# A change to a kernel

A Trainium2 kernel in Tile for eight cores. Each change is traced through the code before it is run; then its result is given, and at the end why.

## The inputs

From the reference program:

~~~python
D_MODEL = 1024
BATCH = 1
SEQ = 1024
DEPTH = 1
MIX_WIDTH = D_MODEL
ATTN_WIDTH = MIX_WIDTH // 2
CONV_WIDTH = MIX_WIDTH - ATTN_WIDTH
DIFF_HEAD_DIM = 64
V_HEAD_DIM = 2 * DIFF_HEAD_DIM
N_ATTN_HEADS = ATTN_WIDTH // V_HEAD_DIM
CONV_KERNEL = 31
FFN_HIDDEN = ((-(-8 * D_MODEL // 3) + 255) // 256) * 256
PLE_DIM = 256
Q_BLOCK = 128
IN_COLS = 3 * ATTN_WIDTH + 2 * CONV_WIDTH
EPS = 1e-6
kernel_name = "hybrid_diffattn_conformer_conv_block"
_drawn_inputs = setup_float32
def setup_float32(seed: int = 0) -> dict:
    key = jax.random.key(0)
    ks = jax.random.split(key, 24)
    f32 = jnp.float32
    def nrm(k, shape, scale):
        return jax.random.normal(k, shape, f32) * scale
    def gain(k, shape):
        return 1.0 + 0.05 * jax.random.normal(k, shape, f32)
    L = DEPTH
    return {
        "x": nrm(ks[0], (BATCH, SEQ, D_MODEL), 1.0),
        "p": nrm(ks[1], (DEPTH, BATCH, SEQ, PLE_DIM), 1.0),
        "attn_norm": gain(ks[2], (L, D_MODEL)),
        "w_in": nrm(ks[3], (L, D_MODEL, IN_COLS), D_MODEL ** -0.5),
        "q_norm": gain(ks[4], (L, DIFF_HEAD_DIM)),
        "k_norm": gain(ks[5], (L, DIFF_HEAD_DIM)),
        "lambda_q1": nrm(ks[6], (L, DIFF_HEAD_DIM), 0.1),
        "lambda_k1": nrm(ks[7], (L, DIFF_HEAD_DIM), 0.1),
        "lambda_q2": nrm(ks[8], (L, DIFF_HEAD_DIM), 0.1),
        "lambda_k2": nrm(ks[9], (L, DIFF_HEAD_DIM), 0.1),
        "head_norm": gain(ks[10], (L, V_HEAD_DIM)),
        "conv_w": nrm(ks[11], (L, CONV_KERNEL, CONV_WIDTH), CONV_KERNEL ** -0.5),
        "conv_b": nrm(ks[12], (L, CONV_WIDTH), 0.02),
        "conv_ln_g": gain(ks[13], (L, CONV_WIDTH)),
        "conv_ln_b": nrm(ks[14], (L, CONV_WIDTH), 0.02),
        "w_out": nrm(ks[15], (L, MIX_WIDTH, D_MODEL), MIX_WIDTH ** -0.5),
        "ffn_norm": gain(ks[16], (L, D_MODEL)),
        "w_gate": nrm(ks[17], (L, D_MODEL, FFN_HIDDEN), D_MODEL ** -0.5),
        "w_up": nrm(ks[18], (L, D_MODEL, FFN_HIDDEN), D_MODEL ** -0.5),
        "w_down": nrm(ks[19], (L, FFN_HIDDEN, D_MODEL), FFN_HIDDEN ** -0.5),
        "ple_norm": gain(ks[20], (L, D_MODEL)),
        "w_ple_gate": nrm(ks[21], (L, D_MODEL, D_MODEL), D_MODEL ** -0.5),
        "w_ple_proj": nrm(ks[22], (L, PLE_DIM, D_MODEL), PLE_DIM ** -0.5),
    }
def setup_float32(seed=0):
    import zlib
    import numpy as np
    out = dict(_drawn_inputs(seed))
    spreads = {}
    factors = {'lambda_q1': 184.04,
     'lambda_k2': 200.0,
     'conv_b': 4.334,
     'conv_ln_g': 2.72,
     'conv_ln_b': 7.948,
     'ple_norm': 26.15,
     'q_norm': 4.344,
     'k_norm': 3.82,
     'head_norm': 2.886,
     'lambda_k1': 8.0,
     'ffn_norm': 2.883}
    for name, (base, spread) in spreads.items():
        noise = np.random.default_rng([zlib.crc32(name.encode()), seed]).standard_normal(out[name].shape)
        drawn = base * np.exp(spread * noise) if base else spread * noise
        out[name] = __import__('jax').numpy.asarray(drawn.astype(out[name].dtype))
    for name, factor in factors.items():
        out[name] = (out[name] * factor).astype(out[name].dtype)
    return out
def setup_inputs():
    return {k: jnp.asarray(v).astype(jnp.bfloat16) for k, v in setup_float32(0).items()}
~~~

## The kernel

This version passes the check below. Parts that the changes do not touch are left out, as marked.

~~~python
import contextlib
import numpy as np
import ml_dtypes
from concourse import bass, mybir
from concourse.libnrt import (
    TRN2_NUM_CORES_PER_NODE,
    PhysicalAddress,
    get_dma_mask_from_physical,
    logical_to_physical_core_id,
)
NODE = TRN2_NUM_CORES_PER_NODE
BF = mybir.dt.bfloat16
F32 = mybir.dt.float32
F16 = mybir.dt.float16
AX = mybir.AxisListType.X
HALF = 1408
NJ = 11
# ... lines 18 to 20 left out
EPS = 1e-6
# ... lines 22 to 41 left out
def kernel(tc, ins, outs):
# ... lines 43 to 45 left out
    out = outs[0]
    b16_np, e16_np, f32_np, per_np = const_tables()
    b16_d = nc.inline_tensor(b16_np, name="b16_c")
    e16_d = nc.inline_tensor(e16_np, name="e16_c")
    f32_d = nc.inline_tensor(f32_np, name="f32_c")
    per_d = nc.inline_tensor(per_np, name="per_c")
    def arms():
        for arm in tc.SwitchCoreId([POOL], n=n_arms):
            tab = T[arm.node_id_4 & 1]
            yield arm, tab, tab.index(arm.pa.phys)
    def send_to(cc, arm, dst_phys, o, i, sem):
        pa = PhysicalAddress.from_phys(dst_phys)
        cc.remote_dma(o, i, remote_sem=sem, pid=pa.pnc, routing_id=pa.rid,
                      dma_engine_mask=get_dma_mask_from_physical(arm.pa.phys, dst_phys))
    def send_partner(cc, o, i, sem):
        for arm, tab, me in arms():
            send_to(cc, arm, tab[me ^ 1], o, i, sem)
    def after(inst, dep):
        if dep is not None:
            tc.add_manual_dep(inst.ins, dep.ins.name, mybir.DependencyInfo(mybir.DependencyClass.Sync, mybir.DependencyReason.DATA), reason="pace")
    x = ins["x"]
    w_in = ins["w_in"]
    with contextlib.ExitStack() as st:
        cp = st.enter_context(tc.sbuf_pool(name="const", bufs=1))
        wp = st.enter_context(tc.sbuf_pool(name="wts", bufs=1))
        sp = st.enter_context(tc.sbuf_pool(name="work", bufs=1))
        sp2 = st.enter_context(tc.sbuf_pool(name="work2", bufs=2))
        ps = st.enter_context(tc.psum_pool(name="ps", bufs=2))
        psw = st.enter_context(tc.psum_pool(name="psw", bufs=1))
        pid = nc.sync.partition_id()
        pid_a = nc.scalar.partition_id()
        pid_p = nc.gpsimd.partition_id()
        hh_s, half_s = nc.sync.snap(pid // 2), nc.sync.snap(pid % 2)
        hh_a = nc.scalar.snap(pid_a // 2)
        hh_p = nc.gpsimd.snap(pid_p // 2)
        xall = sp.tile([128, 4, 1024], BF, name="xall", tag="e1")
        xt = [xall[:, t, :] for t in range(4)]
        wqkv = sp.tile([128, 8, 3, 128], BF, name="wqkv", tag="wqkv")
        wag = sp.tile([128, 2, 8, 128], BF, name="wag", tag="wag")
        def w_cols(hh, s):
            return w_in[0, :, bass.ds(hh * 128 + s * 512, 128)].rearrange("(kt p) c -> p kt c", p=128)
        lam4 = cp.tile([128, 4, 64], BF, name="lam4")
        for i, nm in enumerate(("lambda_q1", "lambda_k1", "lambda_q2", "lambda_k2")):
            nc.scalar.dma_start(out=lam4[:, i, :], in_=ins[nm][0:1, :].broadcast_to([128, 64]))
        for t in range(4):
            nc.sync.dma_start(out=xt[t], in_=x[0, bass.ds(half_s * 512 + t * 128, 128), :])
        for s in (1, 0, 2):
            nc.sync.dma_start(out=wqkv[:, :, s, :], in_=w_cols(hh_s, s))
        e16 = cp.tile([128, 128], F16, name="e16")
        nc.gpsimd.dma_start(out=e16[:], in_=e16_d[:, :])
        gA = cp.tile([128, 8], BF, name="gA")
        nc.gpsimd.dma_start(out=gA[:], in_=ins["attn_norm"][0, :].rearrange("(t c) -> c t", c=128))
        b16 = cp.tile([128, 256], BF, name="b16")
        nc.gpsimd.dma_start(out=b16[:], in_=b16_d[:, :])
        identb, o512 = b16[:, 0:128], b16[:, 128:129]
        cw = cp.tile([31, 128], BF, name="cw")
        nc.gpsimd.dma_start(out=cw[:], in_=ins["conv_w"][0, :, bass.ds(hh_p * 128, 128)])
        per = cp.tile([128, 8], F32, name="per")
        nc.gpsimd.dma_start(out=per[:], in_=per_d[bass.ds(pid_p, 1), :, :].rearrange("o p c -> (o p) c"))
        nslope, a_sl, b_sl, m0, m1 = (per[:, i:i + 1] for i in range(5))
        vec = cp.tile([128, 16], BF, name="vec")
        for m in range(2):
            nc.sync.dma_start(out=vec[64 * m:64 * m + 64, 0:1], in_=ins["q_norm"][0:1, :].rearrange("o c -> c o"))
            nc.sync.dma_start(out=vec[64 * m:64 * m + 64, 1:2], in_=ins["k_norm"][0:1, :].rearrange("o c -> c o"))
        nc.sync.dma_start(out=wag[:, 1], in_=w_cols(hh_s, 4))
        nc.sync.dma_start(out=wag[:, 0], in_=w_cols(hh_s, 3))
        f32c = cp.tile([128, 256], F32, name="f32c")
        nc.sync.dma_start(out=f32c[:], in_=f32_d[:, :])
        identf, onesf = f32c[:, 0:128], f32c[:, 128:256]
        gH = cp.tile([128, 128], BF, name="gH")
        nc.sync.dma_start(out=gH[:], in_=ins["head_norm"][0:1, :].broadcast_to([128, 128]))
        nc.sync.dma_start(out=vec[:, 3:4], in_=ins["conv_b"][0:1, bass.ds(hh_s * 128, 128)].rearrange("o c -> c o"))
        nc.sync.dma_start(out=vec[:, 4:8], in_=ins["conv_ln_g"][0, :].rearrange("(t c) -> c t", c=128))
        nc.sync.dma_start(out=vec[:, 8:12], in_=ins["conv_ln_b"][0, :].rearrange("(t c) -> c t", c=128))
        xr = sp.tile([128, 1024], BF, name="xr")
        pr = sp.tile([128, 256], BF, name="pr")
        for a in range(2):
            nc.sync.dma_start(out=pr[64 * a:64 * a + 64, :], in_=ins["p"][0, 0, bass.ds(pid * 64 + 512 * a, 64), :])
            nc.sync.dma_start(out=xr[64 * a:64 * a + 64, :], in_=x[0, bass.ds(pid * 64 + 512 * a, 64), :])
        wpp = wp.tile([128, 2, 1024], BF, name="wpp")
# ... lines 126 to 132 stand in the diff
        wpg = wp.tile([128, 8, 1024], BF, name="wpg")
        def bulk(gate):
            todo = []
            wo_v = ins["w_out"][0].rearrange("(kt p) d -> p kt d", p=128)
            wpg_v = ins["w_ple_gate"][0].rearrange("(kt p) d -> p kt d", p=128)
            for i in (2, 3, 0, 1):
                todo.append((wo[:, 2 * i:2 * i + 2, :], wo_v[:, 2 * i:2 * i + 2, :]))
            todo.append((gF[:], ins["ffn_norm"][0:1, :].broadcast_to([128, 1024])))
            for j0 in range(0, NJ, 2):
                j1 = min(NJ, j0 + 2)
                for wt, nm in ((wg, "w_gate"), (wu, "w_up")):
                    todo.append((wt[:, :, 128 * j0:128 * j1],
                                 ins[nm][0, :, bass.ds(half_s * HALF + 128 * j0, 128 * (j1 - j0))].rearrange("(kt p) f -> p kt f", p=128)))
# ... lines 146 to 152 stand in the diff
            for o, i in todo:
                d = nc.sync.dma_start(out=o, in_=i)
                after(d, prev[0])
                prev = [prev[1], d]
        def bc(ap, shape, dim):
            return ap.unsqueeze(dim).to_broadcast(shape)
        st.enter_context(tc.manual_schedule(engines={mybir.EngineType.PE, mybir.EngineType.Activation, mybir.EngineType.DVE, POOL}))
        def pow_half(out_, in_, eps):
            nc.gpsimd.tensor_scalar(in_, in_, eps, None, op0=ALU.add)
            nc.gpsimd.tensor_tensor(out=out_, in0=in_, in1=nhalf[:, 0:in_.shape[-1]], op=ALU.pow)
        nhalf = cp.tile([128, 8], F32, name="nhalf")
# ... lines 164 to 172 stand in the diff
        kT = sp.tile([128, 512], F16, name="kT")
        kTp = sp.tile([128, 512], F16, name="kTp")
        qT = sp.tile([128, 512], F16, name="qT")
        vu = sp.tile([128, 544], BF, name="vu")
        vup = sp.tile([128, 544], BF, name="vup")
        gv = cp.tile([128, 16], F32, name="gv")
        cwt = cp.tile([128, 32], BF, name="cwt")
        diag = sp.tile([128, 31, 128], BF, name="diag", tag="e1")
        strip = cp.tile([128, 2, 896], F32, name="strip")
        tps, pqs, qks, rms, sqs = {}, {}, {}, {}, {}
        def A0(t):
            junk = sp2.tile([128, 1024], BF, name="junk", tag="hN")
            ms = sp2.tile([128, 1], F32, name="ms")
            nc.scalar.activation(junk[:], xt[t], ACT.Square, scale=1.0 / 32, accum_out=ms[:])
            rs2 = sp2.tile([128, 1], F32, name="rs2")
            pow_half(rs2[:], ms[:], EPS)
            return rs2
        def A1(t, rs2):
            hb = sp2.tile([128, 1024], F16, name="hb")
            nc.vector.tensor_scalar(hb[:], xt[t], rs2[:], None, op0=ALU.mult)
# ... lines 193 to 200 stand in the diff
            pq = pqs[t - t % 2][:, t % 2, 0:256]
            for k in range(8):
                nc.tensor.matmul(pq, lhsT=hT[:, k, t * 128:(t + 1) * 128], rhs=wqkv[:, k, 0:2].rearrange("p s c -> p (s c)"), start=(k == 0), stop=(k == 7))
            sqs[t] = sp2.tile([128, 4, 64], F32, name="sq")
            nc.scalar.activation(sqs[t][:].rearrange("p a b -> p (a b)"), pq, ACT.Square, scale=0.125)
        def V(t):
            pv = pqs[t - t % 2][:, t % 2, 256:384]
            for k in range(8):
                nc.tensor.matmul(pv, lhsT=hT[:, k, t * 128:(t + 1) * 128], rhs=wqkv[:, k, 2], start=(k == 0), stop=(k == 7))
        def Vc(t):
            nc.scalar.copy(vu[:, t * 128:(t + 1) * 128], pqs[t - t % 2][:, t % 2, 256:384])
        def R(t):
            sm = sp2.tile([128, 4], F32, name="sm")
            nc.vector.reduce_sum(sm[:], sqs[t][:], axis=AX)
            rms[t] = sp2.tile([128, 4], F32, name="rm")
            pow_half(rms[t][:], sm[:], EPS)
        def M(t):
            pq = pqs[t - t % 2][:, t % 2, 0:256]
            qk = sp2.tile([128, 4, 64], F16, name="qk")
            nc.vector.tensor_tensor(qk[:], pq.rearrange("p (a b) -> p a b", a=4), bc(rms[t][:], [128, 4, 64], 2), op=ALU.mult)
            qks[t] = psw.tile([128, 2, 2, 128], F16, name="qkp", tag="w") if t % 2 == 0 else qks[t - 1]
            for i in range(2):
                nc.tensor.transpose(qks[t][:, t % 2, i, :], qk[:, 2 * i:2 * i + 2, :].rearrange("p a b -> p (a b)"), e16[:])
        def X(t):
            nc.scalar.activation(kT[:, t * 128:(t + 1) * 128], qks[t][:, t % 2, 1, :], ACT.Copy, scale=gv[:, 1:2])
            nc.scalar.activation(qT[:, t * 128:(t + 1) * 128], qks[t][:, t % 2, 0, :], ACT.Copy, scale=gv[:, 0:1])
        def diag_taps(t0, t1):
            n = t1 - t0
            nc.gpsimd.tensor_tensor(out=diag[:, t0:t1, :], in0=bc(identb, [128, n, 128], 1), in1=bc(cwt[:, t0:t1], [128, n, 128], 2), op=ALU.mult)
        def diag_act(t0, t1):
            for t in range(t0, t1):
                nc.scalar.activation(diag[:, t, :], identb, ACT.Copy, scale=cwf[:, t:t + 1])
        lp = sp.tile([128, 2, 64], F32, name="lp")
        ls = sp.tile([128, 2], F32, name="ls")
        le = sp.tile([128, 2], F32, name="le")
        lam = cp.tile([128, 8], F32, name="lam")
        cc2 = cp.tile([128, 2], F32, name="cc2")
        epso = cp.tile([128, 1], F32, name="epso")
        U = sp.tile([128, 542], BF, name="U")
        def proj_T(i):
            pt = psw.tile([128, 512], F32, name="pt", tag="mc"[i])
            for k in range(8):
                nc.tensor.matmul(pt[:], lhsT=wag[:, i, k, :], rhs=hT[:, k, :], start=(k == 0), stop=(k == 7))
            return pt
        nc.vector.tensor_tensor(lp[:, 0, :], lam4[:, 0, :], lam4[:, 1, :], op=ALU.mult)
        nc.vector.tensor_tensor(lp[:, 1, :], lam4[:, 2, :], lam4[:, 3, :], op=ALU.mult)
        nc.vector.reduce_sum(ls[:], lp[:], axis=AX)
        nc.scalar.activation(le[:], ls[:], ACT.Exp)
        nc.vector.tensor_tensor(lam[:, 0:1], le[:, 0:1], le[:, 1:2], op=ALU.subtract)
        nc.vector.tensor_scalar(lam[:, 1:2], lam[:, 0:1], 0.8 - 0.6, None, op0=ALU.add)
        nc.vector.scalar_tensor_tensor(lam[:, 2:3], lam[:, 1:2], -1.0, lam[:, 1:2], op0=ALU.mult, op1=ALU.max)
        nc.vector.tensor_scalar(lam[:, 2:3], lam[:, 2:3], 1.0, None, op0=ALU.max)
        nc.vector.reciprocal(cc2[:, 0:1], lam[:, 2:3])
        nc.vector.scalar_tensor_tensor(cc2[:, 1:2], lam[:, 1:2], -1.0, cc2[:, 0:1], op0=ALU.mult, op1=ALU.mult)
# ... lines 255 to 309 stand in the diff
        nc.vector.tensor_copy(vu[:, 512:528], U[:, 15:31])
        nc.vector.tensor_copy(vu[:, 528:544], U[:, 511:527])
        nc.vector.tensor_copy(gv[:, 3:4], vec[:, 3:4])
# ... lines 313 to 325 stand in the diff
        kTs = (kT, kTp)
        vs = (vu, vup)
# ... lines 328 to 334 stand in the diff
            S_ = ps.tile([128, 2, 512], F32, name="S", tag="s")
            for b in range(2):
                nc.tensor.matmul(S_[:, b, :], lhsT=qT[64 * m:64 * m + 64, qt * 128:(qt + 1) * 128],
# ... lines 338 to 347 stand in the diff
            nc.vector.tensor_tensor(rz[:], rz[:], cc2[:], op=ALU.mult)
            D = sp2.tile([128, 2, 128], BF, name="D")
            for m in range(2):
                nc.vector.tensor_scalar(D[:, m, :], identb, rz[:, m:m + 1], None, op0=ALU.mult)
            Ds[qt] = D
        def Wm(qt):
            D = Ds[qt]
            W_ = psw.tile([128, 8, 128], F32, name="W", tag="w")
            for k in range(8):
                for m in range(2):
                    nc.tensor.matmul(W_[:, k, :], lhsT=P8[:, qt % 2, m, k * 128:(k + 1) * 128], rhs=D[:, m, :], start=(m == 0), stop=(m == 1))
# ... lines 359 to 366 stand in the diff
            for k in range(8):
                nc.tensor.matmul(po[:], lhsT=wT[:, k, :], rhs=vs[k // 4][:, (k % 4) * 128:(k % 4 + 1) * 128], start=(k == 0), stop=(k == 7))
            osq = sp2.tile([128, 128], F32, name="osq")
            oss = sp2.tile([128, 1], F32, name="oss")
            nc.scalar.activation(osq[:], po[:], ACT.Square, scale=128 ** -0.5, accum_out=oss[:])
            orss[qt] = sp2.tile([128, 1], F32, name="ors")
            pow_half(orss[qt][:], oss[:], epso[:])
        def O2(qt):
            on = sp2.tile([128, 128], BF, name="on")
            nc.vector.scalar_tensor_tensor(on[:], pos[qt][:], orss[qt][:], gH[:], op0=ALU.mult, op1=ALU.mult)
            pT_ = psw.tile([128, 128], BF, name="poT", tag="m")
            nc.tensor.transpose(pT_[:], on[:], identb)
            nc.scalar.activation(oT[:, 2 * qt:2 * qt + 2, :].rearrange("p a b -> p (a b)"), pT_[:], ACT.Copy, scale=1.0 - (0.8 - 0.6))
        pcs = {}
        def conv(t0, t1):
            if t0 == 0:
                pcs["pc"] = psw.tile([128, 512], F32, name="pc", tag="c")
            pc = pcs["pc"]
            for tap in range(t0, t1):
                nc.tensor.matmul(pc[:], lhsT=diag[:, tap, :], rhs=U[:, tap:tap + 512], start=(tap == 0), stop=(tap == 30))
            if t1 == 31:
# ... lines 388 to 424 stand in the diff
        dab = sp.tile([128, 2, 128], F32, name="dab")
        z = sp.tile([128, 4, 128], F16, name="z", tag="z")
        tz = sp.tile([128, 4, 128], F32, name="tz", tag="tz")
        cT = sp.tile([128, 4, 128], BF, name="cT")
        lnp = {}
        def LN1():
            nc.scalar.activation(ysq[:], y4, ACT.Square)
            pst = psw.tile([128, 2], F32, name="pst", tag="c")
            for i, src in enumerate((y4, ysq)):
                for t in range(4):
                    nc.tensor.matmul(pst[:, i:i + 1], lhsT=src[:, t, :], rhs=o512, start=(t == 0), stop=(t == 3))
            nc.vector.tensor_copy(mv[:, 0:2], pst[:])
            nc.vector.scalar_tensor_tensor(mv[:, 2:3], mv[:, 0:1], -1.0, mv[:, 0:1], op0=ALU.mult, op1=ALU.mult)
            nc.vector.tensor_tensor(mv[:, 3:4], mv[:, 1:2], mv[:, 2:3], op=ALU.add)
            nc.vector.tensor_scalar(mv[:, 3:4], mv[:, 3:4], 0.0, None, op0=ALU.max)
            pow_half(mv[:, 4:5], mv[:, 3:4], EPS)
        def LN2():
            nc.vector.scalar_tensor_tensor(mv[:, 5:6], mv[:, 0:1], -1.0, mv[:, 4:5], op0=ALU.mult, op1=ALU.mult)
            for i in range(2):
                nc.vector.tensor_scalar(dab[:, i, :], identf, mv[:, 4 + i:5 + i], None, op0=ALU.mult)
            pab = lnp["pab"] = psw.tile([128, 2, 128], F32, name="pab", tag="c")
            nc.tensor.matmul(pab[:].rearrange("p a b -> p (a b)"), lhsT=onesf, rhs=dab[:].rearrange("p a b -> p (a b)"), start=True, stop=True)
        def LN3():
            pab = lnp["pab"]
            nc.vector.tensor_tensor(tz[:], y4, bc(pab[:, 0, :], [128, 4, 128], 1), op=ALU.mult)
            nc.vector.tensor_tensor(z[:], tz[:], bc(pab[:, 1, :], [128, 4, 128], 1), op=ALU.add)
            for t in range(4):
                nc.vector.tensor_scalar(z[:, t, :], z[:, t, :], gv[:, 4 + t:5 + t], gv[:, 8 + t:9 + t], op0=ALU.mult, op1=ALU.add)
            nc.scalar.activation(tz[:], z[:], ACT.Tanh)
        def LN4():
            nc.vector.scalar_tensor_tensor(cT[:], tz[:], 1.0, z[:], op0=ALU.add, op1=ALU.mult)
        o4 = oR[:].rearrange("p (t a) f -> p t (a f)", a=2)
        pph = sp.tile([128, 1024], F32, name="pph", tag="wqkv")
        def ple_proj():
            pT_ps = psw.tile([128, 2, 128], BF, name="pT_ps", tag="m")
            for k in range(2):
                nc.tensor.transpose(pT_ps[:, k, :], pr[:, k * 128:(k + 1) * 128], identb)
            pT = sp.tile([128, 2, 128], BF, name="pT")
            nc.vector.tensor_copy(pT[:], pT_ps[:])
            pp = ps.tile([128, 2, 512], F32, name="pp", tag="s")
            for k in range(2):
# ... lines 466 to 478 stand in the diff
        O2(3)
        LN4()
        po1 = psw.tile([128, 2, 512], F32, name="po1", tag="w")
        def w_out(base):
            for t in range(4):
                lh = cT[:, t, :] if base == 4 else o4[:, t, :]
                for n in range(2):
                    nc.tensor.matmul(po1[:, n, :], lhsT=lh, rhs=wo[:, base + t, n * 512:(n + 1) * 512],
                                     start=(base == 4 and t == 0), stop=(base == 0 and t == 3))
# ... lines 488 to 520 stand in the diff
        actT = sp.tile([128, NJ, 2, 128], BF, name="actT", tag="sb8")
        groups = [(0, 1), (2, 3), (4, 5), (6, 7), (8, 9), (10,)]
        gus = {}
        def gate_up(g, rows):
            if g not in gus:
                gus[g] = ps.tile([128, 2, 2, 256], F32, name="gu_ps", tag="s")
            gu = gus[g]
            r0, r1 = rows
            for i, j in enumerate(groups[g]):
                for b, wt in ((0, wg), (1, wu)):
                    for k in range(8):
                        nc.tensor.matmul(gu[:, i, b, 128 * r0:128 * r1], lhsT=wt[:, k, j * 128:(j + 1) * 128], rhs=h2[:, r0:r1, k, :],
                                         start=(k == 0), stop=(k == 7))
        def act(g):
            n = len(groups[g])
            j0 = groups[g][0]
            sl = sp2.tile([128, 2, 256], F32, name="silu", tag="wT")
            nc.scalar.activation(sl[:, 0:n, :], gus[g][:, 0:n, 0, :], ACT.Silu)
            nc.vector.tensor_tensor(actT[:, j0:j0 + n].rearrange("p j a b -> p j (a b)"), gus[g][:, 0:n, 1, :], sl[:, 0:n, :], op=ALU.mult)
        def down(pd, g, r):
            for j in groups[g]:
                for n in range(2):
                    nc.tensor.matmul(pd[n], lhsT=actT[:, j, r, :], rhs=wd[:, j, n * 512:(n + 1) * 512], start=(j == 0), stop=(j == NJ - 1))
        ev = [sp.tile([128, 8, 512], BF, name=f"ev{n}", tag=f"e{n}") for n in range(2)]
        for n in range(2):
            nc.gpsimd.memset(ev[n][:], 0.0)
        gate_up(0, (0, 1))
        gate_up(1, (0, 1))
        gate_up(0, (1, 2))
        act(0)
        gate_up(1, (1, 2))
# ... lines 552 to 564 stand in the diff
        nc.scalar.copy(fdp[:, 0:512], pdp[0])
        nc.vector.tensor_copy(fdp[:, 512:1024], pdp[1])
# ... lines 567 to 598 stand in the diff
~~~

## The check

Each version is built for the chip and then run in the instruction-level simulator with its race detector on. The run must end, and the outputs must be finite and agree with the reference within bounds. A version can fail by a data race, a semaphore race, a deadlock, NaN or inf, wrong values, a read of memory that it has not written, or a refusal by the build. The simulator fills memory that was never written with NaN and refuses most reads of bytes that still belong to an earlier tile. Tile gives a tile its slot at its first write; tiles of one tag take their slots in the order in which the code first writes them, while other ready work may be reordered; a deadlock over slots is found when the kernel is built.

## Change 1, to the kernel above

~~~diff
--- before.py
+++ after.py
@@ -126,7 +126,8 @@
         nc.sync.dma_start(out=wpp[:], in_=ins["w_ple_proj"][0].rearrange("(kt p) d -> p kt d", p=128))
         wo = wp.tile([128, 8, 1024], BF, name="wo")
         gF = cp.tile([128, 1024], BF, name="gF")
-        gP = cp.tile([128, 1024], BF, name="gP")
+        gP = cp.tile([128, 8], BF, name="gP")
+        nc.sync.dma_start(out=gP[:], in_=ins["ple_norm"][0, :].rearrange("(t c) -> c t", c=128))
         wg = wp.tile([128, 8, HALF], BF, name="wg")
         wu = wp.tile([128, 8, HALF], BF, name="wu")
         wd = wp.tile([128, NJ, 1024], BF, name="wd")
@@ -146,7 +147,6 @@
             for j0 in range(0, NJ, 2):
                 j1 = min(NJ, j0 + 2)
                 todo.append((wd[:, j0:j1, :], ins["w_down"][0, bass.ds(half_s * HALF + 128 * j0, 128 * (j1 - j0)), :].rearrange("(j p) d -> p j d", p=128)))
-            todo.append((gP[:], ins["ple_norm"][0:1, :].broadcast_to([128, 1024])))
             for i in range(4):
                 todo.append((wpg[:, 2 * i:2 * i + 2, :], wpg_v[:, 2 * i:2 * i + 2, :]))
             prev = [gate, gate]
@@ -164,9 +164,14 @@
         nc.vector.memset(nhalf[:], -0.5)
         zt = sp.tile([128, 512], BF, name="zt")
         nc.vector.memset(zt[:], 0.0)
-        wps = psw.tile([128, 512], F32, name="wps", tag="w")
-        for i in range(13):
-            nc.tensor.matmul(wps[:], lhsT=zt[:, 0:128], rhs=zt[:], start=True, stop=True)
+        wps = ps.tile([128, 512], F32, name="wps", tag="s")
+        def warm(n):
+            for i in range(n):
+                nc.tensor.matmul(wps[:], lhsT=zt[:, 0:128], rhs=zt[:], start=True, stop=True)
+        def keep(dst, n):
+            for i in range(n):
+                nc.tensor.matmul(dst, lhsT=zt[:, 0:128], rhs=zt[:, 0:dst.shape[-1]], start=False, stop=False)
+        warm(14)
         iot = sp.tile([128, 896], F32, name="iot", tag="x1")
         nc.gpsimd.iota(iot[:], pattern=[[-1, 896]], base=384, channel_multiplier=1, allow_small_or_imprecise_dtypes=True)
         hT = sp.tile([128, 8, 512], F16, name="hT", tag="e0")
@@ -193,8 +198,10 @@
             tps[t] = psw.tile([128, 8, 128], F16, name="tp", tag="mc"[t % 2])
             for k in range(8):
                 nc.tensor.transpose(tps[t][:, k, :], hb[:, k * 128:(k + 1) * 128], e16[:])
-        def Bv(t):
-            nc.vector.tensor_tensor(hT[:, :, t * 128:(t + 1) * 128], tps[t][:], bc(gA[:], [128, 8, 128], 2), op=ALU.mult)
+        def Bv(t, na=0):
+            for k in range(na):
+                nc.scalar.activation(hT[:, k, t * 128:(t + 1) * 128], tps[t][:, k, :], ACT.Copy, scale=gAf[:, k:k + 1])
+            nc.vector.tensor_tensor(hT[:, na:8, t * 128:(t + 1) * 128], tps[t][:, na:8, :], bc(gA[:, na:8], [128, 8 - na, 128], 2), op=ALU.mult)
         def Q(t):
             if t % 2 == 0:
                 pqs[t] = ps.tile([128, 2, 512], F32, name="pq2", tag="s")
@@ -255,55 +262,58 @@
         nc.vector.scalar_tensor_tensor(epso[:], cc2[:, 0:1], EPS, cc2[:, 0:1], op0=ALU.mult, op1=ALU.mult)
         rs0 = A0(0)
         rs1 = A0(1)
+        gAf = cp.tile([128, 8], F32, name="gAf")
+        nc.vector.tensor_copy(gAf[:], gA[:])
         A1(0, rs0)
         rs2_ = A0(2)
+        warm(2)
         A1(1, rs1)
         Bv(0)
         rs3 = A0(3)
+        warm(3)
+        A1(2, rs2_)
+        Bv(1)
+        A1(3, rs3)
+        warm(3)
+        nc.scalar.activation(strip[:, 1, :], iot[:], ACT.Identity, scale=a_sl, bias=b_sl)
+        Q(0)
+        Bv(2, 3)
+        Q(1)
+        Bv(3, 3)
+        R(0)
         cwp = psw.tile([128, 32], BF, name="cwp", tag="w")
         nc.tensor.transpose(cwp[:, 0:31], cw[:], identb[0:31, 0:31])
+        Q(2)
         cwf = cp.tile([128, 32], F32, name="cwf")
         nc.vector.tensor_scalar(cwf[:, 0:31], cwp[:, 0:31], 0.5, None, op0=ALU.mult)
         nc.vector.tensor_copy(cwt[:, 0:31], cwf[:, 0:31])
-        A1(2, rs2_)
-        Q(0)
-        Bv(1)
-        A1(3, rs3)
-        nc.scalar.activation(strip[:, 1, :], iot[:], ACT.Identity, scale=a_sl, bias=b_sl)
-        R(0)
-        Q(1)
-        Bv(2)
-        diag_taps(0, 3)
+        R(1)
         M(0)
-        R(1)
-        Q(2)
         diag_act(22, 25)
-        Bv(3)
+        Q(3)
         nc.vector.tensor_scalar(gv[:, 0:1], vec[:, 0:1], 0.125, None, op0=ALU.mult)
         nc.vector.tensor_copy(gv[:, 1:2], vec[:, 1:2])
-        diag_taps(3, 6)
+        R(2)
         M(1)
-        R(2)
-        Q(3)
         X(0)
-        diag_taps(6, 9)
+        V(0)
+        R(3)
+        M(2)
         X(1)
-        V(0)
         V(1)
-        diag_act(25, 28)
-        M(2)
-        R(3)
         V(2)
+        M(3)
+        X(2)
         V(3)
-        X(2)
+        X(3)
+        diag_taps(0, 6)
         pg = proj_T(1)
-        M(3)
-        X(3)
         tg = sp.tile([128, 512], F32, name="tg", tag="tg")
         nc.scalar.activation(tg[:], pg[:], ACT.Tanh, scale=0.5)
         pa_ = proj_T(0)
         for t in range(4):
             Vc(t)
+        diag_act(25, 31)
         nc.scalar.activation(strip[:, 0, :], iot[:], ACT.Abs)
         nc.scalar.activation(strip[:, 0, :], strip[:, 0, :], ACT.Copy, scale=nslope)
         nc.vector.scalar_tensor_tensor(U[:, 15:527], tg[:], 1.0, pa_[:], op0=ALU.add, op1=ALU.mult)
@@ -313,13 +323,12 @@
         nc.vector.tensor_scalar(gv[:, 4:12], vec[:, 4:12], 0.5, None, op0=ALU.mult)
         with tc.collective(replica_groups=G8, shared_outs=[kTp[:], vup[:]], sems=2, stream="pair") as cc:
             send_partner(cc, kTp[:], kT[:], cc.sems[0])
-            diag_taps(9, 12)
+            diag_taps(6, 12)
             cc.wait_inc(cc.sems[0], 16, acquire=[kTp[:]])
             send_partner(cc, vup[:], vu[:], cc.sems[1])
             diag_taps(12, 17)
             cc.wait_inc(cc.sems[1], 16, acquire=[vup[:]])
         diag_taps(17, 22)
-        diag_act(28, 31)
         oT = sp.tile([128, 8, 64], BF, name="oT")
         sb8 = sp.tile([128, 2, 2, 512], F32, name="sb8", tag="sb8")
         P8 = sp.tile([128, 2, 2, 1024], BF, name="P8", tag="P8")
@@ -328,7 +337,7 @@
         yT = sp.tile([128, 8, 64], BF, name="yT")
         yR = sp.tile([128, 8, 64], BF, name="yR")
         oR = sp.tile([128, 8, 64], BF, name="oR")
-        zzs, Ds, wTs, pos, orss = {}, {}, {}, {}, {}
+        zzs, Ds, wTs, pos, orss, mns = {}, {}, {}, {}, {}, {}
         def S(qt, m):
             if m == 0:
                 zzs[qt] = sp2.tile([128, 2], F32, name="zz")
@@ -338,10 +347,12 @@
                                  rhs=kTs[b][64 * m:64 * m + 64, :], start=True, stop=True)
             off = 384 - 128 * qt
             sb_ = sb8[:, m]
-            mn = sp2.tile([128, 1], F32, name="mn")
+            mn = sp.tile([128, 1], F32, name=f"mn{qt}{m}")
             nc.vector.tensor_tensor_reduce(out=sb_, in0=S_[:], in1=strip[:, :, off:off + 512], scale=-1.0, scalar=3.0e38,
                                            op0=ALU.add, op1=ALU.min, accum_out=mn[:])
-            nc.scalar.activation(P8[:, qt % 2, m, :], sb_.rearrange("p a b -> p (a b)"), ACT.Exp, bias=mn[:], scale=-1.0, accum_out=zzs[qt][:, m:m + 1])
+            mns[qt, m] = mn
+        def X_(qt, m):
+            nc.scalar.activation(P8[:, qt % 2, m, :], sb8[:, m].rearrange("p a b -> p (a b)"), ACT.Exp, bias=mns[qt, m][:], scale=-1.0, accum_out=zzs[qt][:, m:m + 1])
         def W(qt):
             rz = sp2.tile([128, 2], F32, name="rz")
             nc.vector.reciprocal(rz[:], zzs[qt][:])
@@ -359,8 +370,8 @@
             wTs[qt] = (sp2.tile([128, 8, 128], BF, name="wT", tag="wT"), W_)
         def E(qt):
             wT, W_ = wTs[qt]
-            nc.scalar.copy(wT[:, 0:5, :], W_[:, 0:5, :])
-            nc.vector.tensor_copy(wT[:, 5:8, :], W_[:, 5:8, :])
+            nc.scalar.copy(wT[:, 0:4, :], W_[:, 0:4, :])
+            nc.vector.tensor_copy(wT[:, 4:8, :], W_[:, 4:8, :])
         def O1(qt):
             wT, _ = wTs[qt]
             po = pos[qt] = psw.tile([128, 128], F32, name="po", tag="m")
@@ -388,37 +399,45 @@
                 nc.scalar.activation(yT[:].rearrange("p a b -> p (a b)"), pc[:], ACT.Identity, bias=gv[:, 3:4])
         S(0, 0)
         S(0, 1)
+        X_(0, 0)
+        X_(0, 1)
+        S(1, 0)
         nc.vector.tensor_scalar(U[:, 0:15], vup[:, 529:544], m1, None, op0=ALU.mult)
         halo = nc.vector.tensor_scalar(U[:, 527:542], vup[:, 512:527], m0, None, op0=ALU.mult)
         bulk(halo)
-        conv(0, 5)
-        S(1, 0)
-        conv(5, 9)
+        conv(0, 4)
         W(0)
         S(1, 1)
+        X_(1, 0)
         Wm(0)
-        conv(9, 14)
+        conv(4, 9)
         E(0)
+        X_(1, 1)
         S(2, 0)
-        conv(14, 19)
+        conv(9, 13)
         O1(0)
         W(1)
         S(2, 1)
+        X_(2, 0)
         Wm(1)
-        conv(19, 25)
+        conv(13, 18)
         E(1)
         O2(0)
+        X_(2, 1)
         S(3, 0)
-        conv(25, 31)
+        conv(18, 23)
         O1(1)
         W(2)
         S(3, 1)
+        X_(3, 0)
         Wm(2)
+        conv(23, 31)
+        E(2)
+        O2(1)
+        X_(3, 1)
         with tc.collective(replica_groups=G8, shared_outs=[yR[:]], sems=1) as cc:
             inc = cc.remote_dma_broadcast_einops(yR[:], yT[:], remote_sem=cc.sems[0], rearrange="R p S f -> S p R f")
             cc.wait_inc(cc.sems[0], inc, acquire=[yR[:]])
-        E(2)
-        O2(1)
         y4 = yR[:].rearrange("p (t a) f -> p t (a f)", a=2)
         ysq = sp.tile([128, 4, 128], BF, name="ysq")
         mv = sp.tile([128, 8], F32, name="mv")
@@ -466,13 +485,13 @@
                 for n in range(2):
                     nc.tensor.matmul(pp[:, n, :], lhsT=pT[:, k, :], rhs=wpp[:, k, n * 512:(n + 1) * 512], start=(k == 0), stop=(k == 1))
             nc.scalar.mul(pph[:], pp[:].rearrange("p a b -> p (a b)"), 0.5)
-        ple_proj()
         O1(2)
         W(3)
         Wm(3)
-        LN1()
+        ple_proj()
         E(3)
         O2(2)
+        LN1()
         LN2()
         O1(3)
         LN3()
@@ -488,33 +507,37 @@
         with tc.collective(replica_groups=G8, shared_outs=[oR[:]], sems=1) as cc:
             inc = cc.remote_dma_broadcast_einops(oR[:], oT[:], remote_sem=cc.sems[0], rearrange="R p S f -> S p R f")
             w_out(4)
+            keep(po1[:, 0, :], 5)
             cc.wait_inc(cc.sems[0], inc, acquire=[oR[:]])
         w_out(0)
-        def resid_norm(pacc, res, dst, gB, nm, hNT):
-            ssq = sp.tile([128, 2], F32, name=f"ssq{nm}")
-            sj = sp2.tile([128, 1024], BF, name=f"sj{nm}", tag="hN")
-            hN = sp2.tile([128, 1024], F16, name=f"hN{nm}", tag="hb")
-            for n in range(2):
-                sl = slice(n * 512, (n + 1) * 512)
-                nc.vector.tensor_tensor(dst[:, sl], pacc[n], res[:, sl], op=ALU.add)
-                nc.scalar.activation(sj[:, sl], dst[:, sl], ACT.Square, scale=1.0 / 32, accum_out=ssq[:, n:n + 1])
-            mse = sp.tile([128, 1], F32, name=f"mse{nm}")
-            nc.vector.tensor_tensor(mse[:], ssq[:, 0:1], ssq[:, 1:2], op=ALU.add)
-            rsd = sp.tile([128, 1], F32, name=f"rsd{nm}")
-            pow_half(rsd[:], mse[:], EPS)
-            for n in range(2):
-                sl = slice(n * 512, (n + 1) * 512)
-                nc.vector.scalar_tensor_tensor(hN[:, sl], dst[:, sl], rsd[:], gB[:, sl], op0=ALU.mult, op1=ALU.mult)
-                tp = psw.tile([128, 4, 128], F16, name="tpn", tag="mc"[n])
-                for k in range(4):
-                    nc.tensor.transpose(tp[:, k, :], hN[:, (4 * n + k) * 128:(4 * n + k + 1) * 128], e16[:])
-                if n == 0:
-                    nc.scalar.copy(hNT[:, 0:4, :], tp[:])
-                else:
-                    nc.vector.tensor_copy(hNT[:, 4:8, :], tp[:])
         x1 = sp.tile([128, 1024], F32, name="x1", tag="x1")
         h2 = sp.tile([128, 2, 8, 128], F16, name="h2", tag="wag")
-        resid_norm([po1[:, 0, :], po1[:, 1, :]], xr, x1, gF, "f", h2[:, 0])
+        ssq = sp.tile([128, 2], F32, name="ssq")
+        sj = sp2.tile([128, 1024], BF, name="sj", tag="hN")
+        x1g = sp2.tile([128, 1024], BF, name="x1g", tag="hb")
+        mse = sp.tile([128, 1], F32, name="mse")
+        rsd = sp.tile([128, 1], F32, name="rsd")
+        dg = sp.tile([128, 128], F16, name="dg")
+        hs = [slice(0, 512), slice(512, 1024)]
+        for n in range(2):
+            nc.vector.tensor_tensor(x1[:, hs[n]], po1[:, n, :], xr[:, hs[n]], op=ALU.add)
+            nc.scalar.activation(sj[:, hs[n]], x1[:, hs[n]], ACT.Square, scale=1.0 / 32, accum_out=ssq[:, n:n + 1])
+        nc.vector.tensor_tensor(x1g[:, hs[0]], x1[:, hs[0]], gF[:, hs[0]], op=ALU.mult)
+        nc.vector.tensor_tensor(mse[:], ssq[:, 0:1], ssq[:, 1:2], op=ALU.add)
+        pow_half(rsd[:], mse[:], EPS)
+        nc.vector.tensor_tensor(x1g[:, hs[1]], x1[:, hs[1]], gF[:, hs[1]], op=ALU.mult)
+        nc.vector.tensor_scalar(dg[:], identf, rsd[:], None, op0=ALU.mult)
+        wsc = psw.tile([128, 512], F32, name="wsc", tag="w")
+        for i in range(10):
+            nc.tensor.matmul(wsc[:], lhsT=zt[:, 0:128], rhs=zt[:], start=True, stop=True)
+        for n in range(2):
+            tp = psw.tile([128, 4, 128], F32, name="tpn", tag="mc"[n])
+            for k in range(4):
+                nc.tensor.matmul(tp[:, k, :], lhsT=x1g[:, (4 * n + k) * 128:(4 * n + k + 1) * 128], rhs=dg[:], start=True, stop=True)
+            if n == 0:
+                nc.scalar.copy(h2[:, 0, 0:4, :], tp[:])
+            else:
+                nc.vector.tensor_copy(h2[:, 0, 4:8, :], tp[:])
         with tc.collective(replica_groups=G8, shared_outs=[h2[:, 1]], sems=1, stream="h2") as cc:
             send_partner(cc, h2[:, 1], h2[:, 0], cc.sems[0])
             cc.wait_inc(cc.sems[0], 16, acquire=[h2[:, 1]])
@@ -552,13 +575,20 @@
         act(1)
         pdp_t = psw.tile([128, 2, 512], F32, name="pdp", tag="w")
         pdp = [pdp_t[:, 0, :], pdp_t[:, 1, :]]
+        gPf = cp.tile([128, 8], F32, name="gPf")
+        nc.vector.tensor_copy(gPf[:], gP[:])
         for g in range(2, 6):
             gate_up(g, (0, 2))
             act(g)
             down(pdp, g - 2, 1)
+            for k in (2 * g - 4, 2 * g - 3):
+                nc.vector.tensor_scalar(wpg[:, k, :], wpg[:, k, :], gPf[:, k:k + 1], None, op0=ALU.mult)
         down(pdp, 4, 1)
         pdo = [psw.tile([128, 512], F32, name="pdo", tag="mc"[n]) for n in range(2)]
-        down(pdo, 0, 0)
+        def down_own(n, j0, j1):
+            for j in range(j0, j1):
+                nc.tensor.matmul(pdo[n][:], lhsT=actT[:, j, 0, :], rhs=wd[:, j, n * 512:(n + 1) * 512], start=(j == 0), stop=(j == NJ - 1))
+        down_own(0, 0, 3)
         down(pdp, 5, 1)
         fdp = sp.tile([128, 1024], BF, name="fdp", tag="z")
         rdp = sp.tile([128, 1024], BF, name="rdp", tag="tz")
@@ -567,32 +597,45 @@
         with tc.collective(replica_groups=G8, shared_outs=[rdp[:]], sems=1, stream="fd") as cc:
             send_partner(cc, rdp[:], fdp[:], cc.sems[0])
             cc.wait_inc(cc.sems[0], 16, acquire=[rdp[:]])
-        for g in range(1, 6):
-            down(pdo, g, 0)
-        nc.vector.tensor_tensor(x1[:], x1[:], rdp[:], op=ALU.add)
+        down_own(0, 3, NJ)
+        down_own(1, 0, NJ)
         x2 = sp.tile([128, 1024], F32, name="x2", tag="P8")
-        h3T = sp.tile([128, 8, 128], F16, name="h3T", tag="tg")
-        resid_norm(pdo, x1, x2, gP, "p", h3T[:])
+        x2b = sp2.tile([128, 1024], BF, name="x2b", tag="hb")
+        h3T = sp.tile([128, 8, 128], BF, name="h3T", tag="tg")
+        ssp = sp.tile([128, 2], F32, name="ssp")
+        msp = sp.tile([128, 1], F32, name="msp")
+        rsp = sp.tile([128, 2], F32, name="rsp")
+        sjp = sp2.tile([128, 1024], BF, name="sjp", tag="hN")
         fo = [sp.tile([128, 512], BF, name=f"fo{n}") for n in range(2)]
-        pgts = []
         for n in range(2):
-            pgt = psw.tile([128, 512], F32, name="pgt", tag="mc"[n])
-            pgts.append(pgt)
-            for k in range(8):
-                nc.tensor.matmul(pgt[:], lhsT=h3T[:, k, :], rhs=wpg[:, k, n * 512:(n + 1) * 512], start=(k == 0), stop=(k == 7))
+            nc.vector.tensor_tensor(x1[:, hs[n]], x1[:, hs[n]], rdp[:, hs[n]], op=ALU.add)
+        pgt = ps.tile([128, 2, 512], F32, name="pgt", tag="s")
         for n in range(2):
-            sl = slice(n * 512, (n + 1) * 512)
+            nc.vector.tensor_tensor(x2b[:, hs[n]], pdo[n][:], x1[:, hs[n]], op=ALU.add)
+            tp = psw.tile([128, 4, 128], BF, name="tpb", tag="w")
+            for k in range(4):
+                nc.tensor.transpose(tp[:, k, :], x2b[:, (4 * n + k) * 128:(4 * n + k + 1) * 128], identb)
+            nc.scalar.copy(h3T[:, 4 * n:4 * n + 4, :], tp[:])
+            nc.vector.tensor_tensor(x2[:, hs[n]], pdo[n][:], x1[:, hs[n]], op=ALU.add)
+            nc.scalar.activation(sjp[:, hs[n]], x2[:, hs[n]], ACT.Square, scale=1.0 / 32, accum_out=ssp[:, n:n + 1])
+        nc.vector.tensor_tensor(msp[:], ssp[:, 0:1], ssp[:, 1:2], op=ALU.add)
+        pow_half(rsp[:, 0:1], msp[:], EPS)
+        nc.gpsimd.tensor_scalar(rsp[:, 1:2], rsp[:, 0:1], 0.5, None, op0=ALU.mult)
+        for n, k0 in ((0, 0), (1, 0), (0, 4), (1, 4)):
+            for k in range(k0, k0 + 4):
+                nc.tensor.matmul(pgt[:, n, :], lhsT=h3T[:, k, :], rhs=wpg[:, k, n * 512:(n + 1) * 512], start=(k == 0), stop=(k == 7))
+        for n in range(2):
             th = sp2.tile([128, 512], F32, name="th", tag="wT")
-            nc.scalar.activation(th[:], pgts[n][:], ACT.Tanh, scale=0.5)
-            nc.vector.scalar_tensor_tensor(th[:], th[:], 1.0, pph[:, sl], op0=ALU.add, op1=ALU.mult)
-            nc.vector.tensor_tensor(fo[n][:], th[:], x2[:, sl], op=ALU.add)
+            nc.scalar.activation(th[:], pgt[:, n, :], ACT.Tanh, scale=rsp[:, 1:2])
+            nc.vector.scalar_tensor_tensor(th[:], th[:], 1.0, pph[:, hs[n]], op0=ALU.add, op1=ALU.mult)
+            nc.vector.tensor_tensor(fo[n][:], th[:], x2[:, hs[n]], op=ALU.add)
             with tc.collective(replica_groups=G8, shared_outs=[ev[n][:]], sems=1, stream=f"fin{n}") as cc:
                 for arm, tab, me in arms():
                     send_to(cc, arm, tab[me - me % 8], ev[n][:, me % 8, :], fo[n][:], cc.sems[0])
                     if me % 8 == 0:
                         tot = sum(bin(get_dma_mask_from_physical(tab[me + r], tab[me])).count("1") for r in range(8))
                         cc.wait_inc(cc.sems[0], tot, acquire=[ev[n][:]])
+        for n in range(2):
             for a in range(2):
-                eng = nc.sync if a == 0 else nc.scalar
-                eng.dma_start(out=out[0, 512 * a:512 * a + 512, 512 * n:512 * n + 512].rearrange("(r i) c -> i r c", i=64),
-                              in_=ev[n][64 * a:64 * a + 64, :, :])
+                nc.sync.dma_start(out=out[0, 512 * a:512 * a + 512, 512 * n:512 * n + 512].rearrange("(r i) c -> i r c", i=64),
+                                  in_=ev[n][64 * a:64 * a + 64, :, :])
~~~

### Trace

1. The hunks, in order.
 - gP: [128,1024] becomes [128,8], loaded by a sync DMA with a strided view; the broadcast load leaves `bulk`.
 - wps: moves from psw tag "w" to ps tag "s"; helpers `warm` and `keep`; `warm(14)`.
 - Bv: takes `na`; ACT and DVE share tps, and ACT reads gAf.
 - Projection phase: new order of Q, R, M, X, V, cwp and the diag parts; gAf is new.
 - Pair collective: diag_taps(6,12) inside; diag_act(28,31) removed after it.
 - Attention: the exp of S splits into X_; mn gets eight names; E splits 4/4; conv cut differently.
 - Middle: `ple_proj()` moves from before `O1(2)` to after `Wm(3)`; LN1 moves after `O2(2)`.
 - After w_out: `keep`, the norm inlined with dg, wsc in tag "w", tpn in tags "m" and "c".
 - FFN and PLE: gPf scales wpg, down_own, x2b, tpb in tag "w", pgt in tag "s", tanh scaled by rsp; output DMAs all on sync.

2. gP. Column t of partition c holds ple_norm[128t+c]. wpg[p,k,:] carries row 128k+p, so `wpg[:, k, :] * gPf[:, k:k+1]` applies the right gain. For g = 2, 3, 5 the k pairs are (0,1), (2,3), (6,7); g = 4 gives (4,5). Each of the eight rows is scaled once, after its DMA.

3. wps. Does tag "s" with 2 buffers block? Its first write is warm(14), its last is `warm(3)` just before Q(0). pq2 for t=0 takes the other slot; pq2 for t=2 waits for wps, whose last writer is already ahead of it on TensorE. This closes. zt is set by memset before use.

4. Bv(2,3). ACT reads tps[:, 0:3] and DVE tps[:, 3:8] in one 2 KiB bank. Could they collide? The Trainium skill (PSUM) says two engines on one bank and quadrant raise an error, reads against reads included. Tile's bank tracking serializes two engines within a tensor, so the pair is ordered. gAf is written by DVE before Bv(0); hT rows 0:3 and 3:8 are disjoint and together complete.

5. Projection order, slots by hand. sq has 2: Q(2) needs sqs[0], read by R(0), which stands earlier; Q(3) needs R(1), also earlier. rm has 2: R(2) needs M(0), R(3) needs M(1); both earlier. cwp in "w" is read into cwf before M(0) writes qkp.
 M(2) opens a new qkp in "w" while X(1), the last reader of the old one, comes later in the code. Is that a cycle? TensorE waits at M(2)'s transposes for X(1). X(1) is on ACT, behind X(0), diag_act(22,25) and the squares of Q(0..3). All these need only work that stands ahead of M(2)'s transposes. ACT advances, X(1) reads, the slot frees. No cycle.

6. diag. Taps 0-6, 6-12, 12-17 and 17-22 on Pool with 22-25 and 25-31 on ACT cover 0..30. Its first write follows A1(3), the last reader of xall in tag "e1". cwf and cwt precede every use.

7. Attention. sb8[:,m] is rewritten by S(qt+1,m) only after X_(qt,m): S(1,0) after X_(0,0), S(2,0) after X_(1,0), S(3,1) after X_(2,1). P8 half 0 is rewritten by X_(2,0) after Wm(0), half 1 by X_(3,0) after Wm(1). W(qt) follows both X_(qt,·). The eight mn tiles are never reused. conv pieces 0-4, 4-9, 9-13, 13-18, 18-23 and 23-31 cover all taps before the yT broadcast.
 Tag "w": Wm(1) follows E(0), Wm(2) follows E(1), Wm(3) follows E(2). These close.

8. The moved ple_proj. Tag "m" belongs to psw, which has `bufs=1`. Its users here are `po` in O1, `poT` in O2, and `pT_ps = psw.tile([128, 2, 128], BF, name="pT_ps", tag="m")`.
 New order: O1(2), W(3), Wm(3), ple_proj(), E(3), O2(2).
 O1(2) writes po for qt=2 into the only slot. Its readers are the ACT square in O1 and, in O2(2), `nc.vector.scalar_tensor_tensor(on[:], pos[qt][:], orss[qt][:], ...)`. So the slot stays taken until the DVE instruction of O2(2) has run.
 ple_proj now sits between them. Its TensorE transposes are the first writes of pT_ps and wait for that slot. The next DVE instruction of ple_proj is `nc.vector.tensor_copy(pT[:], pT_ps[:])`, which waits for those transposes.

9. Can the DVE instruction of O2(2) pass the tensor_copy, as X(1) could proceed in step 5? There the blocked engine (TensorE) and the freeing engine (ACT) differed. Here the freeing read is on DVE, behind an instruction on DVE that waits for the slot. `tc.manual_schedule(engines={... PE, ... Activation, ... DVE, POOL})` names DVE, so DVE is taken in the order written: tensor_copy of pT, the DVE part of E(3), then O2(2). The Trainium skill (TensorE) also gives VectorE a strict FIFO queue, so the chip does not reorder it either.
 The cycle is: transposes of pT_ps → release of po(2) → scalar_tensor_tensor of O2(2) → tensor_copy of pT → transposes of pT_ps.
 In the old order ple_proj stood before O1(2): the slot had been freed by the ACT copy of poT in O2(1), and pT_ps was read before po(2) was written. The move creates the cycle.

10. The remaining places. `keep` adds zero products to po1[:,0,:] inside the open group (start only at base 4, t 0), so the sums are unchanged. wsc in "w" waits for the two DVE reads of po1, which come earlier. dg is diag(rsd), so x1g.T @ dg is the normalised transpose; the tpn and h2 halves match. pdo uses two banks and each group runs j = 0..10. tpb in "w" follows the fdp copies of pdp, and its second use follows the ACT copy to h3T. pgt's two groups, although interleaved, lie in different banks of a [128,2,512] F32 tile. rsp[:,1:2] = 0.5·rsp gives the tanh scale. No second fault appears.

11. Weighing. Step 9 does not depend on timing: one slot, one DVE order, a closed loop. It is met while slots are assigned, before any simulated value exists. The remaining doubt is whether manual_schedule holds DVE strictly to code order, which its naming of that engine supports. The forecast is a deadlock over the "m" slot, found when the kernel is built.

Verdict before the run: it deadlocks (chance of passing: 7 in 100).

### Result

The version deadlocked.

~~~text
concourse.bass_interp.DeadlockException: Deadlock detected!
Tile pT_ps_1292 (needed by I-1293, InstMatmult from kernel.py::480) is waiting for a slot of tag 'm' of pool 'psw' (bufs=1); all of that tag's slots are held by po_1253.
If the tiles on a line above must be live at the same time, raise bufs= for their tag or give some of them another tag.
Core 0, ins I-1294, InstMatmult from kernel.py::480 deadlocked waiting for instruction I-1293, InstMatmult from kernel.py::480 to start in instruction I-1294
Core 0, ins I-1296, InstTensorCopy from kernel.py::482 deadlocked waiting for instruction I-1293, InstMatmult from kernel.py::480 to complete in instruction I-1296
Core 0, ins I-1296, InstTensorCopy from kernel.py::482 deadlocked waiting for instruction I-1294, InstMatmult from kernel.py::480 to complete in instruction I-1296
Core 0, ins I-1298, InstMatmult from kernel.py::486 deadlocked waiting for instruction I-1296, InstTensorCopy from kernel.py::482 to complete in instruction I-1298
Core 0, ins I-1298, InstMatmult from kernel.py::486 deadlocked waiting for instruction I-1294, InstMatmult from kernel.py::480 to start in instruction I-1298
Core 0, ins I-1299, InstMatmult from kernel.py::486 deadlocked waiting for instruction I-1296, InstTensorCopy from kernel.py::482 to complete in instruction I-1299
Core 0, ins I-1299, InstMatmult from kernel.py::486 deadlocked waiting for instruction I-1298, InstMatmult from kernel.py::486 to start in instruction I-1299
Core 0, ins I-1300, InstMatmult from kernel.py::486 deadlocked waiting for instruction I-1298, InstMatmult from kernel.py::486 to start in instruction I-1300
Core 0, ins I-1300, InstMatmult from kernel.py::486 deadlocked waiting for instruction I-1299, Ins
~~~

## Trying a fix

Steps 8 and 9 found this: `pT_ps_1292` waits for psw's one "m" slot, held by `po_1253`, and I-1296 is the DVE copy in the loop; the message is cut. `ple_proj()` has to leave the O1(2)–O2(2) span; directly after `O2(2)` keeps it behind `Wm(3)`.

~~~diff
--- before.py
+++ after.py
@@ -489,7 +489,7 @@
         W(3)
         Wm(3)
-        ple_proj()
         E(3)
         O2(2)
+        ple_proj()
         LN1()
         LN2()
~~~

By then DVE has read po(2) and the ACT copy releases poT before pT_ps is written; the pT copy on DVE frees "m" before O1(3). The "s" slots need only reads by S and `pph`, all earlier in code. No buffer is added. The doubt is a later fault the build deadlock hid, such as a collective race or the bf16 rounding of x1g and the scaled wpg. Chance of passing: 88 in 100.

The patched version passed the check.

The run confirms that the build orders everything and that no later fault was hidden; the patched version was not run on a chip. The patch cures the fault for the check. It gives up `ple_proj()` as TensorE work between `Wm(3)` and `E(3)`, and puts it directly ahead of `LN1()`. "has to leave" is too strong: the message also offers "another tag". The change's other hunks passed together; none was tested alone.

## Why change 1 failed

In a single-slot tag the last use of a tile must not wait, through data or through the code order of an engine, for the first write of the tag's next tile. Here the last read of po for qt=2 stood on the vector engine behind the copy of pT, which reads the next tile. The rule comes from `bufs=1`, the shared `tag="m"` and the engines that `manual_schedule` names. Before the change `ple_proj()` stood before `O1(2)`, so pT_ps was read out before po for qt=2 was first written.

On a chip. The build stops while the instructions are being ordered, so no program exists and nothing reaches a chip.

The trace in hindsight. The forecast was right. Steps 8 and 9 decided it, and both hold. The result settles the doubt left in step 11, whether `manual_schedule` holds the vector engine to code order: had that engine been free to run the read in `O2(2)` ahead of the copy of pT, the read would have freed the slot. Step 10 named no second fault, and the patched version, which keeps those places as they were, supports that. The decision needed no left-out line.

To carry over. When a block is moved between a tile's write and its last read, check whether it first writes a tile of the same single-slot tag and whether the old tile's last read then waits for that write, either through data or behind an instruction on an engine held to code order.
